# A change to a kernel

A Trainium2 kernel in Tile. Each change is traced through the code before it is run; then its result is given, and at the end why.

## The inputs

From the reference program:

~~~python
D_MODEL = 1024
BATCH = 1
SEQ = 512
DEPTH = 1
CHUNK = 64
Q_BLOCK = 128
EPS = 1e-6
D_MIX = D_MODEL
M_HEADS = 4
M_WIDTH = D_MIX // 2
M_HEAD_DIM = M_WIDTH // M_HEADS
CONV_WIDTH = 4
A_HEADS = 4
A_WIDTH = D_MIX - M_WIDTH
A_HEAD_DIM = A_WIDTH // A_HEADS
A_QK_DIM = A_HEAD_DIM // 2
IN_SIZES = (2 * M_WIDTH, M_WIDTH, M_WIDTH, M_HEADS, M_HEADS, A_WIDTH, A_WIDTH, A_WIDTH)
IN_COLS = sum(IN_SIZES)
IN_SPLITS = tuple(int(s) for s in np.cumsum(IN_SIZES)[:-1])
N_GROUPS = 4
EXPERTS_PER_GROUP = 8
N_EXPERTS = N_GROUPS * EXPERTS_PER_GROUP
TOP_K = 2
D_EXPERT = D_MODEL // 2
MOE_BLOCK = 256
PLE_DIM = 256
MIX_WIDTH = D_MODEL
POOL_WIDTH = MIX_WIDTH // 2
POOL_WINDOWS = (2, 4, 8, 16)
N_POOL_GROUPS = len(POOL_WINDOWS)
POOL_GROUP = POOL_WIDTH // N_POOL_GROUPS
HEAD_DIM = 64
ATTN_WIDTH = MIX_WIDTH - POOL_WIDTH
N_Q_HEADS = ATTN_WIDTH // HEAD_DIM
N_KV_HEADS = 2
GQA_GROUP = N_Q_HEADS // N_KV_HEADS
KV_WIDTH = N_KV_HEADS * HEAD_DIM
WINDOW = 128
BLOCK = 128
def setup_inputs(seed=0):
    out = dict(first_inputs(seed))
    for name, value in second_inputs(seed + 1).items():
        if name != "x":
            out[name + "_2"] = value
    return out
def setup_inputs(seed=0):
    import zlib
    import numpy as np
    out = dict(_drawn_inputs(seed))
    spreads = {}
    factors = {'norm1_w': 2.843,
     'b_igate': 64.0,
     'conv_b': 4.494,
     'm_norm_w': 3.349,
     'q_norm_w': 5.755,
     'k_norm_w': 4.75,
     'lambda_q1': 5.272,
     'a_norm_w': 3.881,
     'norm2_w': 3.847,
     'b_group': 6.177,
     'b_expert': 4.472,
     'attn_sinks_2': 200.0,
     'ln1_b_2': 2.889,
     'ln2_b_2': 3.154,
     'b_ple_gate_2': 8.0}
    for name, (base, spread) in spreads.items():
        noise = np.random.default_rng([zlib.crc32(name.encode()), seed]).standard_normal(out[name].shape)
        drawn = base * np.exp(spread * noise) if base else spread * noise
        out[name] = __import__('jax').numpy.asarray(drawn.astype(out[name].dtype))
    for name, factor in factors.items():
        out[name] = (out[name] * factor).astype(out[name].dtype)
    return out
~~~

## The kernel

This version passes the check below. Parts that the changes do not touch are left out, as marked.

~~~python
import math
from contextlib import ExitStack
import concourse.bass as bass
import concourse.tile as tile
from concourse import mybir
from concourse._compat import with_exitstack
F32 = mybir.dt.float32
F32R = mybir.dt.float32r
I32 = mybir.dt.int32
U32 = mybir.dt.uint32
AF = mybir.ActivationFunctionType
ALU = mybir.AluOpType
AX = mybir.AxisListType
PSUM = bass.MemoryType.PSUM
S, D = 512, 1024
NT = 4
EPS = 1e-6
BIG = 1e30
WB = 2112
LAMBDA_INIT = 0.8 - 0.6 * math.exp(0.0)
@with_exitstack
def hybrid_moe_block(ctx: ExitStack, tc: tile.TileContext, A, out):
    nc = tc.nc
    V, P, T, G = nc.vector, nc.scalar, nc.tensor, nc.gpsimd
    def bcast(ap, n, offset=0):
        return bass.AP(tensor=ap.tensor, offset=ap.offset + offset, ap=[[0, 128], [1, n]])
    const = ctx.enter_context(tc.tile_pool(name="const", bufs=1))
    small = ctx.enter_context(tc.tile_pool(name="small", bufs=4))
    big = ctx.enter_context(tc.tile_pool(name="big", bufs=3))
    psp = ctx.enter_context(tc.tile_pool(name="psp", bufs=2, space=PSUM))
    slots = ctx.enter_context(tc.tile_pool(name="slots", bufs=1, side="right"))
    NSLOT = 11
    RO = (10, 0, 1, 2, 4, 3, 5, 6, 7, 8, 9)
    def slot(i, dt=F32):
        return slots.tile([128, WB], dt, name=f"slot{i}", tag=f"s{i}")
    cur = {"raw": (0, 1), "hi": (2, 3), "lo": (4, 5), "n": 0}
    NPS = {"mm": 3, "sc": 2, "pt": 2, "po": 1}
    def bank(tag, shape=(128, 512)):
        return psp.tile(list(shape), F32, name=f"ps_{tag}", tag=tag, bufs=NPS[tag])
    def big_tile(shape, dt, name):
        return big.tile(shape, dt, name=name, tag="b16", bufs=3)
    def wload(parts, nk, n):
        raw = slot(cur["raw"][cur["n"] % 2])
        rv = raw[:, :nk * n].rearrange("p (k n) -> p k n", k=nk)
        o = 0
        for src, c, *ks in parts:
            if ks:
                nc.sync.dma_start(rv[:, ks[0]:ks[1]], src)
            else:
                nc.sync.dma_start(rv[:, :, o:o + c], src)
                o += c
        return rv
    def wsplit(rv, nk, n):
        hi = slot(cur["hi"][cur["n"] % 2], F32R)
        lo = slot(cur["lo"][cur["n"] % 2], F32R)
        cur["n"] += 1
        hv = hi[:, :nk * n].rearrange("p (k n) -> p k n", k=nk)
        lv = lo[:, :nk * n].rearrange("p (k n) -> p k n", k=nk)
        for h in range(2):
            s = slice(nk // 2 * h, nk // 2 * (h + 1))
            P.activation(hv[:, s], rv[:, s], AF.Copy)
            V.tensor_tensor(lv[:, s], rv[:, s], hv.bitcast(F32)[:, s], op=ALU.subtract)
        return hv, lv
    def wblock(parts, nk=8, n=256):
        return wsplit(wload(parts, nk, n), nk, n)
    def mm3(ps, lh, ll, rh, rl, first=True, last=True):
        seq = list(zip(lh, rh)) + list(zip(lh, rl)) + list(zip(ll, rh))
        for i, (a, b) in enumerate(seq):
            T.matmul(ps, a, b, start=first and i == 0, stop=last and i == len(seq) - 1)
    def rsqrt(dst, xh, n):
        t = small.tile([128, n], I32, name=f"rsi{n}")
        V.tensor_scalar(t, xh.bitcast(I32), 1, None, op0=ALU.logical_shift_right)
        y = small.tile([128, n], F32, name=f"rsy{n}")
        V.tensor_scalar(y.bitcast(I32), t, -1.0, 1593268703.0, op0=ALU.mult, op1=ALU.add)
        a = small.tile([128, n], F32, name=f"rsa{n}")
# ... lines 76 to 82 left out
    def run_all(*gens):
        gens = [iter(g) for g in gens]
        while gens:
            gens = [g for g in gens if next(g, StopIteration) is not StopIteration]
# ... lines 87 to 89 left out
    pA = es1.enter_context(tc.tile_pool(name="pA", bufs=1))
    esx = ExitStack()
    px = esx.enter_context(tc.tile_pool(name="px", bufs=2))
    xts = []
    n1row = px.tile([128, D], F32, name="n1row", bufs=1)
    for t in range(NT):
        xt = px.tile([128, D], F32, name="xt", bufs=4)
# ... lines 97 to 100 left out
    def wi(c0, n):
        return [(w_in[:, :, c0:c0 + n], n)]
    C_MV, C_MO, C_G, C_AQ, C_AK, C_AV = 1024, 1536, 2048, 2056, 2568, 3080
    jp = const.tile([128, 128], I32)
    G.iota(jp, pattern=[[1, 128]], base=0, channel_multiplier=-1)
    ident = const.tile([128, 128], F32)
    V.tensor_scalar(ident, jp, 0.0, None, op0=ALU.is_equal)
# ... lines 108 to 111 left out
    def half_ms(ss, n, eps):
        ms = small.tile([128, 1], F32, name="ms")
        V.tensor_scalar(ms, ss, 0.5 / n, 0.5 * eps, op0=ALU.mult, op1=ALU.add)
        return ms
    def turn(src, t, dh, dl, nch=8, c0=0):
        for j in range(0, nch, 4):
            pt = bank("pt", (128, 4, 128))
            for c in range(4):
                T.transpose(pt[:, c], src[:, (j + c) * 128:(j + c + 1) * 128], ident)
            ts = slice(t * 128, (t + 1) * 128)
            P.activation(dh[:, c0 + j:c0 + j + 4, ts], pt, AF.Copy)
            V.tensor_tensor(dl[:, c0 + j:c0 + j + 4, ts], pt, dh.bitcast(F32)[:, c0 + j:c0 + j + 4, ts], op=ALU.subtract)
    for t in range(NT):
        xn = px.tile([128, D], F32, name="xn")
        ss = small.tile([128, 1], F32, name="ss")
        P.activation(xn, xts[t], AF.Square, accum_out=ss)
        rs = small.tile([128, 1], F32, name="rs")
        rsqrt(rs, half_ms(ss, D, EPS), 1)
        V.scalar_tensor_tensor(xn, xts[t], rs, n1row, op0=ALU.mult, op1=ALU.mult)
# ... lines 131 to 134 left out
    wk = es1.enter_context(tc.tile_pool(name="wk", bufs=2, reuse_waits="tile"))
    tri_incl = pA.tile([128, 128], F32)
    V.tensor_scalar(tri_incl, jp, 0.0, None, op0=ALU.is_ge)
    tri_strict = const.tile([128, 128], F32)
    V.tensor_scalar(tri_strict, jp, 0.0, None, op0=ALU.is_gt)
    ones = const.tile([128, 128], F32)
    V.memset(ones, 1.0)
    maskadd = pA.tile([128, 128], F32)
    V.tensor_scalar(maskadd, jp, 0.0, -BIG, op0=ALU.is_lt, op1=ALU.mult)
    NR = 56
    vrow = pA.tile([NR, 128], F32)
    VC = {}
# ... lines 147 to 157 left out
    cols = const.tile([128, NR], F32)
    def col(nm, i=0):
        c = VC[nm] + i
        return cols[:, c:c + 1]
    lam4 = pA.tile([128, 4, 64], F32)
    for i, nm in enumerate(("lambda_q1", "lambda_k1", "lambda_q2", "lambda_k2")):
        G.dma_start(lam4[:, i], bcast(A[nm], 64))
    gb = pA.tile([128, 8], F32)
    G.dma_start(gb[:, 0:4], bcast(A["b_igate"], 4))
    G.dma_start(gb[:, 4:8], bcast(A["b_fgate"], 4))
    mnw = pA.tile([128, 128], F32)
    G.dma_start(mnw, bcast(A["m_norm_w"], 128))
    anw = pA.tile([128, 128], F32)
# ... lines 171 to 174 left out
    neglam = const.tile([128, 1], F32)
    le = small.tile([128, 2], F32, name="le")
    lj = small.tile([128, 64], F32, name="lj")
# ... lines 178 to 180 left out
    lx = small.tile([128, 2], F32, name="lx")
    P.activation(lx, le, AF.Exp)
    V.scalar_tensor_tensor(neglam, lx[:, 1:2], LAMBDA_INIT, lx[:, 0:1], op0=ALU.subtract, op1=ALU.subtract)
    wqk = const.tile([128, 1], F32)
    V.scalar_tensor_tensor(wqk, col("q_norm_w"), 0.125, col("k_norm_w"), op0=ALU.mult, op1=ALU.mult)
    V.tensor_scalar(anw, anw, 1.0 - LAMBDA_INIT, None, op0=ALU.mult)
    def tok_proj(w, t, ncol, c0=0):
        hi, lo = w
        ps = bank("mm")
        ts = slice(t * 128, (t + 1) * 128)
        mm3(ps[:, :ncol], [hTh[:, k, ts] for k in range(8)], [hTl[:, k, ts] for k in range(8)],
            [hi[:, k, c0:c0 + ncol] for k in range(8)], [lo[:, k, c0:c0 + ncol] for k in range(8)])
        return ps
    def feat_proj(w, c0):
        hi, lo = w
        ps = bank("mm")
        mm3(ps, [hi[:, k, c0:c0 + 128] for k in range(8)], [lo[:, k, c0:c0 + 128] for k in range(8)],
            [hTh[:, k] for k in range(8)], [hTl[:, k] for k in range(8)])
        return ps
    mv1 = slot(10)[:, :NT * 4 * 129].rearrange("p (t h d) -> p t h d", t=NT, h=4)
    gpre = pA.tile([128, NT, 8], F32)
# ... lines 202 to 205 left out
    def qk_slab(hd, i):
        if hd not in qks:
            qks[hd] = slot(6 + hd)
        return qks[hd][:, i * S:(i + 1) * S]
    def hm_slab(chunk, i):
        pr = (chunk // 2 + 2) % 4
        if pr not in hms:
            hms[pr] = slot(6 + pr, F32R)
        j = 2 * (chunk % 2) + i
        return hms[pr][:, j * S:(j + 1) * S]
    def qk_units(c0, b, is_k, blk=None):
        blk = blk or wblock(wi(c0 + 256 * b, 256))
        qn = []
        for t in range(NT):
            ps = tok_proj(blk, t, 256)
            sq = wk.tile([128, 256], F32, name="sq")
            P.activation(sq, ps[:, :256], AF.Square)
            q = wk.tile([128, 4, 64], F32, name="qn", bufs=5)
            P.activation(q, ps[:, :256].rearrange("p (g d) -> p g d", g=4), AF.Copy)
            ss = small.tile([128, 4], F32, name="qss")
            V.tensor_reduce(ss, sq.rearrange("p (g d) -> p g d", g=4), axis=AX.X, op=ALU.add)
            ms = small.tile([128, 4], F32, name="qms")
            V.tensor_scalar(ms, ss, 0.5 / 64, 0.5 * EPS, op0=ALU.mult, op1=ALU.add)
            rs = small.tile([128, 4], F32, name="qrs")
# ... lines 230 to 250 left out
    def copy_units(c0, b, dst):
        blk = wblock(wi(c0 + 256 * b, 256))
        for t in range(NT):
            ps = tok_proj(blk, t, 256)
            dst(t, b, ps[:, :256])
            yield
    def av_dst(t, b, ps):
        P.activation(av[:, t, 256 * b:256 * b + 256], ps, AF.Copy)
    def mv_dst(t, b, ps):
        P.activation(mv1[:, t, 2 * b:2 * b + 2, :128], ps.rearrange("p (h d) -> p h d", h=2), AF.Copy)
    def mo_units(b):
        n = 256 if b == 0 else 264
        blk = wblock(wi(C_MO + 256 * b, n), n=n)
        for t in range(NT):
            ps = tok_proj(blk, t, n)
            th = wk.tile([128, 256], F32, name="sq")
            P.activation(th, ps[:, :256], AF.Tanh, scale=0.5)
            if b:
                V.tensor_tensor(gpre[:, t], ps[:, 256:264], gb, op=ALU.add)
            V.tensor_scalar(tsg[:, t, 256 * b:256 * b + 256], th, 1.0, None, op0=ALU.add)
            yield
    def diff_units(h):
        po = bank("po", (128, NT, 128))
        r0s = small.tile([128, NT], F32, name="r0s")
        for t in range(NT):
            L = (t + 1) * 128
            ts = slice(t * 128, t * 128 + 128)
            nm = small.tile([128, 2], F32, name="nm")
            sm = small.tile([128, 2], F32, name="sm")
            p = []
            for c in range(2):
# ... lines 282 to 287 left out
                pc = wk.tile([128, S], F32, name=f"p{c}")
# ... lines 289 to 291 left out
            rr = small.tile([128, 2], F32, name="rr")
            V.reciprocal(rr, sm)
            V.tensor_copy(r0s[:, t:t + 1], rr[:, 0:1])
            cc = small.tile([128, 1], F32, name="cc")
# ... lines 296 to 300 left out
            aT = wk.tile([128, 4, 128], F32, name="aT")
# ... lines 302 to 304 left out
        o = wk.tile([128, NT, 128], F32, name="oh")
# ... lines 306 to 309 left out
    def norm_turn(o, wrow, eps, chunk):
        sq = wk.tile([128, NT, 128], F32, name="nsq", bufs=1)
        P.activation(sq, o, AF.Square)
        ss = small.tile([128, NT], F32, name="qss")
        V.tensor_reduce(ss, sq, axis=AX.X, op=ALU.add)
        ms = small.tile([128, NT], F32, name="qms")
        V.tensor_scalar(ms, ss, 0.5 / 128, 0.5 * eps, op0=ALU.mult, op1=ALU.add)
        rs = small.tile([128, NT], F32, name="qrs")
        rsqrt(rs, ms, NT)
        pt = bank("pt", (128, 4, 128))
# ... lines 320 to 322 left out
        ptf = pt.rearrange("p a b -> p (a b)")
# ... lines 324 to 326 left out
        V.tensor_tensor(hmTl[chunk], ptf, hmTh[chunk].bitcast(F32), op=ALU.subtract)
    gcol = pA.tile([128, NT, 4], F32)
    em = pA.tile([128, NT, 4], F32)
    mrow_d = tc.dram_tile([4, S], F32, name="mrow_d")
    def gates():
        gi = gpre[:, :, 0:4]
        gf = gpre[:, :, 4:8]
        gt = pA.tile([128, 6, NT, 4], F32, name="gt")
# ... lines 335 to 343 left out
        V.tensor_tensor(gcol, gi, pF, op=ALU.subtract)
# ... lines 345 to 348 left out
        grow = wk.tile([4, S], F32, name="p0")
        V.tensor_copy(grow, pg)
        Mrow = wk.tile([4, S], F32, name="p1")
        V.tensor_tensor_scan(Mrow, grow, grow, 0.0, op0=ALU.max, op1=ALU.max)
# ... lines 353 to 359 left out
    def mlstm_proj_units(h):
        blk = wblock([(w_in[:, :, h * 128:(h + 1) * 128], 128), (w_in[:, :, 512 + h * 128:512 + (h + 1) * 128], 128)])
        for i in range(2):
            ps = feat_proj(blk, 128 * i)
            ch = 4 * i + h
            y = wk.tile([128, S], F32, name=f"mqk{i}", bufs=2)
# ... lines 366 to 370 left out
            th = wk.tile([128, S], F32, name="cth", bufs=1)
# ... lines 372 to 375 left out
    def mlstm_units(h):
        q, k = mqk[h, 0], mqk[h, 1]
        MB = wk.tile([128, S], F32, name="MB", bufs=2)
        nc.sync.dma_start(MB, bass.AP(tensor=mrow_d.tensor, offset=mrow_d.offset + h * S, ap=[[0, 128], [1, S]]))
        V.tensor_scalar(MB, MB, -1.0, None, op0=ALU.mult)
        dm = wk.tile([128, 4, 128], F32, name="dm", bufs=1)
        V.tensor_tensor(dm, MB.rearrange("p (a b) -> p a b", a=4),
                        maskadd[:, None, :].to_broadcast([128, 4, 128]), op=ALU.add)
        PT = []
        for j in range(NT):
            n = S - 128 * j
            d = wk.tile([128, n], F32, name=f"D{j}", bufs=1)
# ... lines 388 to 395 left out
        o = wk.tile([128, NT, 128], F32, name="oh")
        for t in range(NT):
# ... lines 398 to 400 left out
            da = small.tile([128, 1], F32, name="da")
            V.tensor_scalar(da, pn[:, 128:129], -1.0, em[:, t, h:h + 1], op0=ALU.mult, op1=ALU.max)
            V.tensor_scalar(da, pn[:, 128:129], da, None, op0=ALU.max)
            rd = small.tile([128, 1], F32, name="rd")
# ... lines 405 to 427 left out
    def wo_tile(w, ws, ks, t, c0, n):
        ps = bank("mm")
        ts = slice(t * 128, (t + 1) * 128)
        mm3(ps[:, :n], [hmTh[k][:, ts] for k in ks], [hmTl[k][:, ts] for k in ks],
            [w[0][:, i, ws:ws + n] for i in range(len(ks))], [w[1][:, i, ws:ws + n] for i in range(len(ks))])
        xs = x1[:, t, c0:c0 + n]
        V.tensor_tensor(xs, ps[:, :n], xs, op=ALU.add)
    def woA_units():
        for b in range(4):
            w = wblock([(w_out[:, 4:8, 256 * b:256 * b + 256], 256, 0, 4), (w_out[:, 0:2, 256 * b:256 * b + 256], 256, 4, 6)],
                       nk=6, n=256)
            for t in range(NT):
                wo_tile(w, 0, (4, 5, 6, 7, 0, 1), t, 256 * b, 256)
                yield
    run_all(mlstm_units(2), mlstm_proj_units(3))
    nc.sync.dma_start(x1, x_in)
    run_all(mlstm_units(3), woA_units())
    woB = wblock([(w_out[:, 2:4], D)], nk=2, n=D)
    es1.close()
    wg_d = A["w_gate"].rearrange("o e (k p) n -> (o e) p k n", p=128)
    wu_d = A["w_up"].rearrange("o e (k p) n -> (o e) p k n", p=128)
    wd_d = A["w_down"].rearrange("o e (k p) n -> (o e) p k n", p=128)
    chunk_src = []
    for pr in range(16):
        for src in (wg_d, wu_d):
            for kh in range(2):
                for e in (2 * pr, 2 * pr + 1):
                    chunk_src.append(src[e, :, 4 * kh:4 * kh + 4, :])
        for nh in range(2):
            for e in (2 * pr, 2 * pr + 1):
                chunk_src.append(wd_d[e, :, :, 512 * nh:512 * nh + 512])
    chunks = []
    def load_chunks(upto):
        while len(chunks) < min(upto, len(chunk_src)):
            i = len(chunks)
            c = slot(RO[i % NSLOT])[:, :2048].rearrange("p (k n) -> p k n", k=4)
            nc.sync.dma_start(c, chunk_src[i])
            chunks.append(c)
    es_rt = ExitStack()
    prt = es_rt.enter_context(tc.tile_pool(name="prt", bufs=1, reuse_waits="tile"))
    es2 = ExitStack()
    pR = es2.enter_context(tc.tile_pool(name="pR", bufs=2, reuse_waits="tile"))
    wr = prt.tile([128, 8, 36], F32, name="wr")
    G.dma_start(wr[:, :, 0:4], A["w_group"].rearrange("o (k p) n -> p (o k) n", p=128))
    G.dma_start(wr[:, :, 4:36], A["w_expert"].rearrange("o (k p) n -> p (o k) n", p=128))
    rb = prt.tile([128, 36], F32, name="rb")
    G.dma_start(rb[:, 0:4], bcast(A["b_group"], 4))
    G.dma_start(rb[:, 4:36], bcast(A["b_expert"], 32))
    pin = prt.tile([128, NT, 256], F32, name="pin")
    G.dma_start(pin, A["p_2"].rearrange("a b (t p) c -> p (a b t) c", p=128))
    for k in range(8):
        V.tensor_scalar(wr[:, k], wr[:, k], col("norm2_w", k), None, op0=ALU.mult)
    ioti = pR.tile([128, 256], I32, name="ioti", bufs=1)
    G.iota(ioti, pattern=[[1, 256]], base=0, channel_multiplier=0)
    io256 = prt.tile([128, 256], F32, name="io256")
    G.tensor_copy(io256, ioti)
    iogi = pR.tile([128, 4, 8], I32, name="iogi", bufs=1)
    G.iota(iogi, pattern=[[1, 4], [0, 8]], base=0, channel_multiplier=0)
    iog = prt.tile([128, 32], F32, name="iog")
    G.tensor_copy(iog, iogi.rearrange("p a b -> p (a b)"))
    lg = prt.tile([128, NT, 40], F32, name="lg")
    G.memset(lg, -3.0e38)
    g8 = prt.tile([128, NT, 8], F32, name="g8")
    e8 = prt.tile([128, NT, 8], F32, name="e8")
    ef = prt.tile([128, NT, 2], F32, name="ef")
    oh = prt.tile([128, NT, 2, 32], F32, name="oh_e")
    tot = prt.tile([128, NT, 32], F32, name="tot")
    rk = prt.tile([128, NT, 2], F32, name="rk")
    slotn = prt.tile([128, NT, 2], F32, name="slotn")
    wt = prt.tile([128, NT, 2], F32, name="wt")
    h2h = big_tile([128, NT, D], F32R, "h2h")
    h2l = big_tile([128, NT, D], F32R, "h2l")
    def one_hot(oh_, sl, t, n):
        o = prt.tile([128, 256], F32, name="o1", bufs=2)
        V.tensor_scalar(o[:, :n], io256[:, :n], sl[:, t, 0:1], None, op0=ALU.is_equal)
        V.scalar_tensor_tensor(oh_[:, t, :n], io256[:, :n], sl[:, t, 1:2], o[:, :n], op0=ALU.is_equal, op1=ALU.add)
    def group_hot():
        return prt.tile([128, NT, 256], F32R, name="ohp", bufs=1)
    def route_tile(t):
        xr = x1[:, t]
        s2 = small.tile([128, 2], F32, name="s2")
        for j in range(2):
            sq = pR.tile([128, 512], F32, name="sq2")
            P.activation(sq, xr[:, 512 * j:512 * j + 512], AF.Square, accum_out=s2[:, j:j + 1])
        hT = pR.tile([128, 8, 128], F32, name="h2T")
        for j in range(2):
            pt = bank("pt", (128, 4, 128))
            for c in range(4):
                T.transpose(pt[:, c], xr[:, (4 * j + c) * 128:(4 * j + c + 1) * 128], ident)
            P.activation(hT[:, 4 * j:4 * j + 4], pt, AF.Copy)
        ss = small.tile([128, 1], F32, name="ss")
        V.tensor_tensor(ss, s2[:, 0:1], s2[:, 1:2], op=ALU.add)
        rs = small.tile([128, 1], F32, name="rs")
# ... lines 521 to 527 left out
        gix = small.tile([128, 8], U32, name="gix")
        V.max_index(gix, g8[:, t], lg[:, t, 0:8])
        gf_ = small.tile([128, 1], F32, name="gixf")
        V.tensor_copy(gf_, gix[:, 0:1])
        el = small.tile([128, 32], F32, name="el")
# ... lines 533 to 535 left out
        eix = small.tile([128, 8], U32, name="eix")
# ... lines 537 to 544 left out
        oj = small.tile([128, 2, 32], F32, name="oj")
        V.tensor_tensor(oj, oh[:, t], pc[:, None, :].to_broadcast([128, 2, 32]), op=ALU.mult)
        V.tensor_reduce(rk[:, t], oj, axis=AX.X, op=ALU.add)
        far = small.tile([128, 2], F32, name="far")
        V.tensor_scalar(far, rk[:, t], 64.0, -65536.0, op0=ALU.is_ge, op1=ALU.mult)
        near = small.tile([128, 2], F32, name="near")
        V.scalar_tensor_tensor(near, ef[:, t], 64.0, rk[:, t], op0=ALU.mult, op1=ALU.add)
        V.tensor_tensor(slotn[:, t], near, far, op=ALU.add)
        one_hot(hot0, slotn, t, 256)
        P.activation(h2h[:, t], xr, AF.Copy, scale=rs)
        if t < NT - 1:
            h2 = pR.tile([128, D], F32, name="h2", bufs=1)
            P.activation(h2, xr, AF.Copy, scale=rs)
            G.tensor_tensor(h2l[:, t], h2, h2h.bitcast(F32)[:, t], op=ALU.subtract)
        else:
            for j in (0, 512):
                V.scalar_tensor_tensor(h2l[:, t, j:j + 512], xr[:, j:j + 512], rs, h2h.bitcast(F32)[:, t, j:j + 512],
                                       op0=ALU.mult, op1=ALU.subtract)
    hot0 = group_hot()
    load_chunks(NSLOT)
    for t in range(NT):
        wo_tile(woB, 0, (2, 3), t, 0, 512)
        wo_tile(woB, 512, (2, 3), t, 512, 512)
        route_tile(t)
    es2.close()
    es3 = ExitStack()
    mp = es3.enter_context(tc.tile_pool(name="mp", bufs=2, reuse_waits="tile"))
    def evict_x(xT, j, ps, nb, n):
        if (j // nb) % 2:
            w = cols[:, VC["norm2_w"] + j:VC["norm2_w"] + j + nb, None]
            V.tensor_tensor(xT[:, j:j + nb, :n], ps, w.to_broadcast([128, nb, n]), op=ALU.mult)
        else:
            for c in range(nb):
                P.activation(xT[:, j + c, :n], ps[:, c], AF.Copy, scale=col("norm2_w", j + c))
    def dispatch(oh_, n, by_tile=False):
        xT = mp.tile([128, 8, 256], F32, name="xT", bufs=1)
        nb = 512 // n
        def part(ps, j, c, t):
            ds_ = slice((j + c) * 128, (j + c) * 128 + 128)
            for i, hh in enumerate((h2h, h2l)):
                T.matmul(ps[:, c], hh[:, t, ds_], oh_[:, t, :n],
                         start=i == 0 and t == 0 and (c == 0 or not by_tile), stop=i == 1 and t == NT - 1,
                         skip_group_check=by_tile)
        if by_tile:
            pss = [bank(b, (128, nb, n)) for b in ("mm", "mm", "mm", "po")]
            for t in range(NT):
                for j in range(4):
                    for c in range(nb):
                        part(pss[j], nb * j, c, t)
            for j in range(4):
                evict_x(xT, nb * j, pss[j], nb, n)
            return xT
        for j in range(0, 8, nb):
            ps = bank("pt", (128, nb, n))
# ... lines 599 to 601 left out
            evict_x(xT, j, ps, nb, n)
        return xT
    def turn_hot(oh_, c0, n):
        pt = bank("pt", (128, NT, 128))
        for t in range(NT):
            T.transpose(pt[:n, t], oh_.bitcast(F32)[:, t, c0:c0 + n], ident)
        oT = mp.tile([128, NT, 128], F32R, name="oT", bufs=2)
        P.activation(oT[:n], pt[:n], AF.Copy)
        return oT
    def expert_rows(xT, c0, n, hot, wsrc):
        ne = n // 64
        gu = []
        for m in range(2):
            ps = bank("mm")
            for kh in range(2):
                for k in range(4):
                    for e in range(ne):
                        T.matmul(ps[64 * e:64 * e + 64], xT[:, 4 * kh + k, c0 + 64 * e:c0 + 64 * e + 64],
                                 wsrc(m, kh, e, k),
                                 start=kh == 0 and k == 0, stop=kh == 1 and k == 3, skip_group_check=True)
            gu.append(ps)
        oT, ws = hot()
        sl = mp.tile([128, 512], F32, name="sl", bufs=1)
        P.activation(sl[:n], gu[0][:n], AF.Silu)
        V.tensor_tensor(sl[:n], sl[:n], gu[1][:n], op=ALU.mult)
        pt = bank("pt", (128, 4, 128))
        for c in range(4):
            T.transpose(pt[:, c, :n], sl[:n, c * 128:(c + 1) * 128], ident[:n, :n])
        hT = mp.tile([128, 4, 128], F32, name="hT", bufs=1)
        P.activation(hT[:, :, :n], pt[:, :, :n], AF.Copy)
        for nh in range(2):
            ps = bank("mm")
            for k in range(4):
                for e in range(ne):
                    T.matmul(ps[64 * e:64 * e + 64], hT[:, k, 64 * e:64 * e + 64], wsrc(2, nh, e, k),
                             start=k == 0, stop=k == 3, skip_group_check=True)
            yh = mp.tile([128, 512], F32R, name="yh", bufs=2)
            yl = mp.tile([128, 512], F32R, name="yl", bufs=2)
            P.activation(yh[:n], ps[:n], AF.Copy, scale=ws[:n])
            V.scalar_tensor_tensor(yl[:n], ps[:n], ws[:n], yh.bitcast(F32)[:n], op0=ALU.mult, op1=ALU.subtract)
            for t in range(NT):
                pc = bank("sc")
                T.matmul(pc, oT[:n, t], yh[:n], start=True, stop=False)
                T.matmul(pc, oT[:n, t], yl[:n], start=False, stop=True)
                xs = x1[:, t, 512 * nh:512 * nh + 512]
                V.tensor_tensor(xs, pc, xs, op=ALU.add)
    xT = dispatch(hot0, 256, by_tile=True)
    gw = prt.tile([128, NT, 8], F32, name="gw")
# ... lines 650 to 657 left out
    wd = prt.tile([128, NT, 2, 32], F32, name="wd")
    V.tensor_tensor(wd, oh, wt[:, :, :, None].to_broadcast([128, NT, 2, 32]), op=ALU.mult)
    V.tensor_tensor(wd[:, :, 0], wd[:, :, 0], wd[:, :, 1], op=ALU.add)
    wds = prt.tile([128, NT, 32, 2], F32R, name="wds")
    V.tensor_copy(wds[:, :, :, 0], wd[:, :, 0])
    V.tensor_tensor(wds[:, :, :, 1], wd[:, :, 0], wds.bitcast(F32)[:, :, :, 0], op=ALU.subtract)
    def slot_weights(oh_, c0, pr):
        pw = bank("po", (128, 4))
        for t in range(NT):
            T.matmul(pw, oh_[:, t, c0:c0 + 128], wds[:, t, 2 * pr:2 * pr + 2].rearrange("p e i -> p (e i)"),
                     start=t == 0, stop=t == NT - 1)
        ws = mp.tile([128, 1], F32, name="ws", bufs=3)
        for e in range(2):
            V.tensor_reduce(ws[64 * e:64 * e + 64], pw[64 * e:64 * e + 64, 2 * e:2 * e + 2], axis=AX.X, op=ALU.add)
        return ws
    def overflow():
# ... lines 674 to 676 left out
        novi = prt.tile([128, 32], I32, name="novi")
        V.tensor_scalar(novi, pcn, 1.0, -1.0, op0=ALU.max, op1=ALU.add)
        V.tensor_scalar(novi, novi, 6, None, op0=ALU.logical_shift_right)
        nov = prt.tile([128, 32], F32, name="nov")
        V.tensor_copy(nov, novi)
        oincl = prt.tile([128, 32], F32, name="oincl")
        V.tensor_tensor_scan(oincl, nov, nov, 0.0, op0=ALU.add, op1=ALU.bypass)
        obase = prt.tile([128, 32], F32, name="obase")
        V.tensor_tensor(obase, oincl, nov, op=ALU.subtract)
        novt = prt.tile([1, 1], I32, name="novt")
        V.tensor_copy(novt, oincl[0:1, 31:32])
        n_over = nc.values_load(novt[0:1, 0:1], min_val=0, max_val=15)
        with tc.If(n_over > 0):
            rki = prt.tile([128, NT, 2], I32, name="rki")
            V.tensor_copy(rki, rk)
            rqi = prt.tile([128, 2, NT, 2], I32, name="rqi")
            V.tensor_scalar(rqi[:, 0], rki, 6, None, op0=ALU.logical_shift_right)
            V.tensor_scalar(rqi[:, 1], rki, 63, None, op0=ALU.bitwise_and)
            rq = prt.tile([128, 2, NT, 2], F32, name="rq")
            V.tensor_copy(rq, rqi)
            osl = prt.tile([128, NT, 2], F32, name="osl")
            for t in range(NT):
                oj = small.tile([128, 2, 32], F32, name="oj")
                V.tensor_tensor(oj, oh[:, t], obase[:, None, :].to_broadcast([128, 2, 32]), op=ALU.mult)
                b0 = small.tile([128, 2], F32, name="ob0")
                V.tensor_reduce(b0, oj, axis=AX.X, op=ALU.add)
                q0 = small.tile([128, 2], F32, name="q0")
# ... lines 704 to 706 left out
                V.tensor_tensor(b0, b0, rq[:, 1, t], op=ALU.add)
                V.tensor_tensor(osl[:, t], b0, q0, op=ALU.subtract)
            ce = prt.tile([1, 16, 32], F32, name="oce")
            V.tensor_tensor(ce, io256[0:1, :16, None].to_broadcast([1, 16, 32]),
                            oincl[0:1, None, :].to_broadcast([1, 16, 32]), op=ALU.is_ge)
            oe = prt.tile([1, 16], F32, name="oe")
            V.tensor_reduce(oe, ce, axis=AX.X, op=ALU.add)
            oei = prt.tile([1, 16], I32, name="oei")
            V.tensor_scalar(oei, oe, 31.0, None, op0=ALU.min)
            oetab = tc.dram_tile([16, 1], I32, name="oetab")
            with nc.allow_non_contiguous_dma(reason="a small table"):
                nc.sync.dma_start(oetab.rearrange("b o -> o b"), oei)
            with tc.For_i(0, n_over, 1) as i:
                ei = prt.tile([1, 1], I32, name="lei")
                nc.sync.dma_start(ei, oetab[bass.ds(i, 1)])
                ev = nc.sync.value_load(ei[0:1, 0:1], min_val=0, max_val=31)
                oh_ = group_hot()
                pw = bank("po", (128, 2))
                for t in range(NT):
                    one_hot(oh_, osl, t, 64)
                    for c in range(2):
                        o = prt.tile([128, 256], F32, name="o1", bufs=2)
                        V.tensor_scalar(o[:, :64], io256[:, :64], osl[:, t, c:c + 1], None, op0=ALU.is_equal)
                        T.matmul(pw[:64, 0:1], o[:, :64], wt[:, t, c:c + 1], start=t == 0 and c == 0,
                                 stop=t == NT - 1 and c == 1)
                ws = mp.tile([128, 1], F32, name="ws", bufs=3)
                V.tensor_copy(ws[:64], pw[:64, 0:1])
                xT = dispatch(oh_, 64)
                oT = turn_hot(oh_, 0, 64)
                def wsrc(m, half, e, k):
                    w = mp.tile([128, 512], F32, name="lw", bufs=2)
                    src = (wg_d, wu_d, wd_d)[m][bass.ds(ev, 1)].rearrange("e p k n -> p (e k) n")
                    nc.sync.dma_start(w, src[:, 4 * half + k] if m < 2 else src[:, k, 512 * half:512 * half + 512])
                    return w
                expert_rows(xT, 0, 64, lambda: (oT, ws), wsrc)
                V.tensor_scalar(osl, osl, -64.0, None, op0=ALU.add)
    for g in range(8):
        if g:
            oh_ = group_hot()
            sl = small.tile([128, NT, 2], F32, name="slp")
# ... lines 747 to 752 left out
        for i in range(2):
            pr = 2 * g + i
            def wsrc(m, half, e, k):
                c = 12 * pr + 4 * m + 2 * half
                if e == 0 and k == 0:
                    load_chunks(c + NSLOT)
                return chunks[c + e][:, k]
            def hot():
                return turn_hot(oh_, 128 * i, 128), slot_weights(oh_, 128 * i, pr)
            expert_rows(xT, 128 * i, 128, hot, wsrc)
        if g == 0:
            overflow()
    es3.close()
    cur.update(raw=(RO[5], RO[6]), hi=(RO[7], RO[8]), lo=(RO[9], RO[10]), n=0)
    w_in2 = A["w_in_2"].rearrange("o (k p) n -> p (o k) n", p=128)
    def wi2(*spans):
        return wblock([(w_in2[:, :, a:b], b - a) for a, b in spans])
    ple = tc.dram_tile([S, D], F32, name="ple")
    pw_h, pw_l = wblock([(A["w_ple_2"].rearrange("o (k p) n -> p (o k) n", p=128), D)], nk=2, n=D)
    kv = wi2((1024, 1280))
    pT = slot(RO[0], F32R)[:, :4 * S].rearrange("p (i k s) -> p i k s", i=2, k=2)
    for k in range(2):
        pt = bank("pt", (128, 4, 128))
        for t in range(NT):
            T.transpose(pt[:, t], pin[:, t, k * 128:(k + 1) * 128], ident)
        ptf = pt.rearrange("p a b -> p (a b)")
        P.activation(pT[:, 0, k], ptf, AF.Copy)
        V.tensor_tensor(pT[:, 1, k], ptf, pT.bitcast(F32)[:, 0, k], op=ALU.subtract)
    es_rt.close()
    es_y = ExitStack()
    py = es_y.enter_context(tc.tile_pool(name="py", bufs=2, reuse_waits="tile"))
    for t in range(NT):
        ts = slice(t * 128, (t + 1) * 128)
        pst = py.tile([128, D], F32, name="pst")
        for h in range(2):
            ps = bank("mm")
            hs = slice(512 * h, 512 * h + 512)
            mm3(ps, [pT[:, 0, k, ts] for k in range(2)], [pT[:, 1, k, ts] for k in range(2)],
                [pw_h[:, k, hs] for k in range(2)], [pw_l[:, k, hs] for k in range(2)])
            P.activation(pst[:, hs], ps, AF.Copy, scale=0.5)
        nc.scalar.dma_start(ple[ts], pst)
    es_y.close()
    h_h = big_tile([128, 8, S], F32R, "h_h")
    h_l = big_tile([128, 8, S], F32R, "h_l")
    def tok3(w, t, ncol, c0=0):
        hi, lo = w
        ps = bank("mm")
        ts = slice(t * 128, (t + 1) * 128)
        mm3(ps[:, :ncol], [h_h[:, k, ts] for k in range(8)], [h_l[:, k, ts] for k in range(8)],
            [hi[:, k, c0:c0 + ncol] for k in range(8)], [lo[:, k, c0:c0 + ncol] for k in range(8)])
        return ps
    def feat3(w, c0, ps=None, a=0, b=S):
        hi, lo = w
        ps = ps or bank("mm")
        mm3(ps[:, a:b], [hi[:, k, c0:c0 + 128] for k in range(8)], [lo[:, k, c0:c0 + 128] for k in range(8)],
            [h_h[:, k, a:b] for k in range(8)], [h_l[:, k, a:b] for k in range(8)])
        return ps
    def quad(i):
        return slot(i, F32R)[:, :4 * S].rearrange("p (c s) -> p c s", c=4)
    yTh = quad(RO[1]), quad(RO[2])
    yTl = quad(RO[3]), quad(RO[4])
    es6 = ExitStack()
    pa = es6.enter_context(tc.tile_pool(name="pa", bufs=2, reuse_waits="tile"))
    scr = pa.tile([128, NT, 2, 256], F32, name="sc")
    ndi = scr.bitcast(I32)[:, 0, 0]
    G.iota(ndi, pattern=[[1, 256]], base=-128, channel_multiplier=-1)
# ... lines 819 to 822 left out
    V.tensor_tensor(ob, ob, ob2, op=ALU.add)
    bias = slot(RO[0])[:, :2048].rearrange("p (c g j) -> p c g j", c=4, g=2)
    for c in range(4):
        for g in range(2):
            V.scalar_tensor_tensor(bias[:, c, g], nd, 2.0 ** -(4 * g + c + 1), ob, op0=ALU.mult, op1=ALU.add)
    sink = pa.tile([128, 2, 4], F32, name="sink", bufs=1)
    nc.scalar.dma_start(sink.rearrange("p a b -> p (a b)"), bcast(A["attn_sinks_2"], 8))
    wp = pa.tile([128, 4, 128], F32, name="wp", bufs=1)
    nc.scalar.dma_start(wp, A["w_pool_2"].rearrange("o g c d -> c (o g) d"))
    cnt = pa.tile([128, 16], I32, name="cnt", bufs=1)
    G.iota(cnt, pattern=[[1, 16]], base=1, channel_multiplier=0)
    cfix = pa.tile([128, 5, 16], F32, name="cfix", bufs=1)
# ... lines 835 to 838 left out
    kT = [pa.tile([128, S], F32, name=f"kT{g}", bufs=1) for g in range(2)]
    vv = pa.tile([128, NT, 128], F32, name="vv", bufs=1)
    ya = pa.tile([128, NT, 512], F32, name="ya", bufs=1)
    pads = [pa.tile([128, 16 + S], F32, name=f"pad{i}", bufs=1) for i in range(3)]
# ... lines 843 to 846 left out
    def swa_units(c, qT):
        sc = pa.tile([128, NT, 2, 256], F32, name="sc")
        mx = small.tile([128, NT, 2], F32, name="wmx")
        for n in range(NT):
            j0 = 0 if n else 128
            for g in range(2):
                ps = bank("sc")
                T.matmul(ps[:, j0:256], qT[:, n * 128:(n + 1) * 128], kT[g][:, (n - 1) * 128 + j0:(n + 1) * 128],
                         start=True, stop=True)
                V.scalar_tensor_tensor(sc[:, n, g, j0:], ps[:, j0:256], 0.125, bias[:, c, g, j0:],
                                       op0=ALU.mult, op1=ALU.add)
            V.tensor_reduce(mx[:, n], sc[:, n, :, j0:], axis=AX.X, op=ALU.max)
# ... lines 859 to 861 left out
        V.tensor_tensor(mx, mx, sk, op=ALU.max)
        nm = small.tile([128, NT, 2], F32, name="wnm")
        V.tensor_scalar(nm, mx, -1.0, None, op0=ALU.mult)
        es_ = small.tile([128, NT, 2], F32, name="wes")
        V.tensor_tensor(es_, nm, sk, op=ALU.add)
        P.activation(es_, es_, AF.Exp)
        sm = small.tile([128, NT, 2], F32, name="wsm")
        po = bank("po", (128, NT, 2, 64))
        for n in range(NT):
# ... lines 871 to 873 left out
            eT = pa.tile([128, 2, 2, 128], F32, name="eT")
# ... lines 875 to 889 left out
        V.tensor_tensor(sm, sm, es_, op=ALU.add)
        rr = small.tile([128, NT, 2], F32, name="wrr")
# ... lines 892 to 896 left out
    def pool_group(g, ps):
# ... lines 898 to 906 left out
        dT = pa.tile([128, S], F32, name="dT", bufs=1)
# ... lines 908 to 914 left out
    def q_units(b):
        q0 = 512 + 128 * b
        w = wi2(*[(q0 + 256 * g + 64 * c, q0 + 256 * g + 64 * c + 64) for c in range(2) for g in range(2)])
        for c in range(2):
            ps = feat3(w, 128 * c)
            qT = pa.tile([128, S], F32, name="qT")
            P.activation(qT, ps, AF.Copy)
            qTs[2 * b + c] = qT
            yield
    def u_units(b):
        w = wi2((256 * b, 256 * b + 256))
        for c in range(2):
            ps = feat3(w, 128 * c)
            pool_group(2 * b + c, ps)
            yield
    for t in range(NT):
        turn(x1[:, t], t, h_h, h_l)
        ps = tok3(kv, t, 128, 128)
        V.tensor_copy(vv[:, t], ps[:, :128])
    ps = feat3(kv, 0)
# ... lines 935 to 938 left out
    ALPHA = 2.0 ** 0.25
    def wo2_block(r0, nh):
        return wblock([(w_out2[:, r0:r0 + 4, 512 * nh:512 * nh + 512], 512)], nk=4, n=512)
    def wo2_tile(w, ks, t, nh):
        ps = bank("mm")
        ts = slice(t * 128, (t + 1) * 128)
        mm3(ps, [yTh[k // 4][:, k % 4, ts] for k in ks], [yTl[k // 4][:, k % 4, ts] for k in ks],
            [w[0][:, i] for i in range(4)], [w[1][:, i] for i in range(4)])
        xs = x1[:, t, 512 * nh:512 * nh + 512]
        if ks[0] == 0:
            V.scalar_tensor_tensor(xs, xs, ALPHA, ps, op0=ALU.mult, op1=ALU.add)
        else:
            V.tensor_tensor(xs, ps, xs, op=ALU.add)
    def wo2A_units():
        for nh in range(2):
            w = wo2_block(0, nh)
            for t in range(NT):
                wo2_tile(w, (0, 1, 2, 3), t, nh)
                yield
# ... lines 958 to 961 left out
    for n in range(NT):
        turn(ya[:, n], n, yTh[1], yTl[1], nch=4)
    es6.close()
    es7 = ExitStack()
    pv = es7.enter_context(tc.tile_pool(name="pv", bufs=2, reuse_waits="tile"))
    def row(nm):
        t = pv.tile([128, D], F32, name="row")
        nc.scalar.dma_start(t, bcast(A[nm], D))
        return t
    bst = [const.tile([128, 2, 6], F32, name=f"bst{t}") for t in range(NT)]
    def ln_stats(t, h):
        V.bn_stats(bst[t][:, h], x1[:, t, 512 * h:512 * h + 512])
    def layer_norm(t, gr, br):
        mv = small.tile([128, 2], F32, name="bmv")
        V.bn_aggr(mv, bst[t])
        ve = small.tile([128, 1], F32, name="ms")
        V.tensor_scalar(ve, mv[:, 1:2], 0.5, 0.5e-5, op0=ALU.mult, op1=ALU.add)
        rs = small.tile([128, 1], F32, name="rs")
        rsqrt(rs, ve, 1)
        V.scalar_tensor_tensor(x1[:, t], x1[:, t], mv[:, 0:1], gr, op0=ALU.subtract, op1=ALU.mult)
        V.scalar_tensor_tensor(x1[:, t], x1[:, t], rs, br, op0=ALU.mult, op1=ALU.add)
    gr, br = row("ln1_g_2"), row("ln1_b_2")
# ... lines 984 to 991 left out
    w_ff2 = A["w_ff2_2"].rearrange("o (g k p) n -> p (o g) k n", p=128, k=8)
    es7.close()
    es7 = ExitStack()
    pf = es7.enter_context(tc.tile_pool(name="pf", bufs=2, reuse_waits="tile"))
    pv = pf
    for hf in range(2):
        qs = [pf.tile([128, 4, S], F32R, name=f"fq{i}", bufs=1) for i in range(3)] + [quad(RO[i]) for i in range(5)]
        fh = [qs[2 * (i // 4)][:, i % 4] for i in range(16)]
        fl = [qs[2 * (i // 4) + 1][:, i % 4] for i in range(16)]
        def ff1_out(i, ps):
            r = pf.tile([128, S], F32, name="fr")
            P.activation(r, ps, AF.Relu)
            V.tensor_tensor(r, ps, r, op=ALU.mult)
            P.activation(fh[i], r, AF.Copy)
            V.tensor_tensor(fl[i], r, fh[i].bitcast(F32), op=ALU.subtract)
        for b in range(8):
            c0 = 2048 * hf + 256 * b
            w = wblock([(w_ff1[:, :, c0:c0 + 256], 256)])
            if hf == 0 and b == 0:
                ps2 = [bank("mm"), bank("mm")]
                for a in (0, 256):
                    for c in range(2):
# ... lines 1014 to 1021 left out
        for nb in range(4):
            cs = slice(256 * nb, 256 * nb + 256)
            last = hf == 1 and nb == 3
            pss = [bank("mm"), bank("mm"), bank("sc"), bank("sc")]
            ws = {}
            def ff2(t, kg):
                hi, lo = ws[kg]
                ts = slice(t * 128, (t + 1) * 128)
                mm3(pss[t][:, :256], [fh[8 * kg + k][:, ts] for k in range(8)], [fl[8 * kg + k][:, ts] for k in range(8)],
                    [hi[:, k, :256] for k in range(8)], [lo[:, k, :256] for k in range(8)],
                    first=kg == 0, last=kg == 1)
            def done(t):
                xs = x1[:, t, cs]
                if hf == 0:
                    V.scalar_tensor_tensor(xs, xs, ALPHA, pss[t][:, :256], op0=ALU.mult, op1=ALU.add)
                else:
                    V.tensor_tensor(xs, xs, pss[t][:, :256], op=ALU.add)
                    if nb % 2:
                        ln_stats(t, nb // 2)
            for kg in range(2):
                ws[kg] = wblock([(w_ff2[:, 2 * hf + kg, :, cs], 256)])
                if not last:
                    for t in range(NT):
# ... lines 1045 to 1055 left out
    pv = es8.enter_context(tc.tile_pool(name="pz", bufs=2, reuse_waits="tile"))
    bg = row("b_ple_gate_2")
    pl = [pv.tile([128, D], F32, name=f"pl{t}", bufs=1) for t in range(NT)]
# ... lines 1059 to 1062 left out
    for b in range(4):
        cs = slice(256 * b, 256 * b + 256)
        w = wblock([(w_pg[:, :, cs], 256)])
        for t in range(NT):
            ps = tok3(w, t, 256)
            z = pv.tile([128, 256], F32, name="z", bufs=4)
# ... lines 1069 to 1074 left out
_INS = ["x", "norm1_w", "w_in", "b_igate", "b_fgate", "conv_w", "conv_b", "m_norm_w", "q_norm_w", "k_norm_w",
# ... lines 1076 to 1079 left out
def kernel(**inputs):
# ... lines 1081 to 1085 left out
    for name in _INS:
        a = _np.ascontiguousarray(inputs[name])
        arrays[f"in_{name}_dram"] = a
        aps[name] = nc.dram_tensor(f"in_{name}_dram", a.shape, mybir.dt.from_np(a.dtype), kind="ExternalInput").ap()
    out = nc.dram_tensor("out_0_dram", (1, S, D), F32, kind="ExternalOutput").ap()
# ... lines 1091 to 1095 left out
~~~

## The check

Each version is built for the chip and then run in the instruction-level simulator with its race detector on. The run must end, and the outputs must be finite and agree with the reference within bounds. A version can fail by a data race, a semaphore race, a deadlock, NaN or inf, wrong values, a read of memory that it has not written, or a refusal by the build. The simulator fills memory that was never written with NaN and refuses most reads of bytes that still belong to an earlier tile. Tile gives a tile its slot at its first write; tiles of one tag take their slots in the order in which the code first writes them, while other ready work may be reordered; a deadlock over slots is found when the kernel is built.

## Change 1, to the kernel above

~~~diff
--- before.py
+++ after.py
@@ -457,11 +457,16 @@
             for e in (2 * pr, 2 * pr + 1):
                 chunk_src.append(wd_d[e, :, :, 512 * nh:512 * nh + 512])
     chunks = []
-    def load_chunks(upto):
-        while len(chunks) < min(upto, len(chunk_src)):
-            i = len(chunks)
-            c = slot(RO[i % NSLOT])[:, :2048].rearrange("p (k n) -> p k n", k=4)
-            nc.sync.dma_start(c, chunk_src[i])
+    ring = []
+    G_PLE = 4
+    cap = [24 * G_PLE + NSLOT - 3]
+    def next_slot(what, dt=F32):
+        ring.append(what)
+        return slot(RO[(len(ring) - 1) % NSLOT], dt)
+    def load_chunks(at):
+        while len(chunks) < min(cap[0], len(chunk_src)) and (len(ring) < NSLOT or ring[-NSLOT] < at):
+            c = next_slot(len(chunks))[:, :2048].rearrange("p (k n) -> p k n", k=4)
+            nc.sync.dma_start(c, chunk_src[len(chunks)])
             chunks.append(c)
     es_rt = ExitStack()
     prt = es_rt.enter_context(tc.tile_pool(name="prt", bufs=1, reuse_waits="tile"))
@@ -475,6 +480,8 @@
     G.dma_start(rb[:, 4:36], bcast(A["b_expert"], 32))
     pin = prt.tile([128, NT, 256], F32, name="pin")
     G.dma_start(pin, A["p_2"].rearrange("a b (t p) c -> p (a b t) c", p=128))
+    praw = prt.tile([128, 2, D], F32, name="praw")
+    G.dma_start(praw, A["w_ple_2"].rearrange("o (k p) n -> p (o k) n", p=128))
     for k in range(8):
         V.tensor_scalar(wr[:, k], wr[:, k], col("norm2_w", k), None, op0=ALU.mult)
     ioti = pR.tile([128, 256], I32, name="ioti", bufs=1)
@@ -561,7 +568,7 @@
                 V.scalar_tensor_tensor(h2l[:, t, j:j + 512], xr[:, j:j + 512], rs, h2h.bitcast(F32)[:, t, j:j + 512],
                                        op0=ALU.mult, op1=ALU.subtract)
     hot0 = group_hot()
-    load_chunks(NSLOT)
+    load_chunks(0)
     for t in range(NT):
         wo_tile(woB, 0, (2, 3), t, 0, 512)
         wo_tile(woB, 512, (2, 3), t, 512, 512)
@@ -740,7 +747,33 @@
                     return w
                 expert_rows(xT, 0, 64, lambda: (oT, ws), wsrc)
                 V.tensor_scalar(osl, osl, -64.0, None, op0=ALU.add)
+    ple = tc.dram_tile([S, D], F32, name="ple")
+    def ple_rows():
+        cap[0] = len(chunk_src)
+        wv = [next_slot(-1, F32R)[:, :2 * D].rearrange("p (k n) -> p k n", k=2) for _ in range(2)]
+        P.activation(wv[0], praw, AF.Copy)
+        V.tensor_tensor(wv[1], praw, wv[0].bitcast(F32), op=ALU.subtract)
+        pT = next_slot(-1, F32R)[:, :4 * S].rearrange("p (i k s) -> p i k s", i=2, k=2)
+        for k in range(2):
+            pt = bank("pt", (128, 4, 128))
+            for t in range(NT):
+                T.transpose(pt[:, t], pin[:, t, k * 128:(k + 1) * 128], ident)
+            ptf = pt.rearrange("p a b -> p (a b)")
+            P.activation(pT[:, 0, k], ptf, AF.Copy)
+            V.tensor_tensor(pT[:, 1, k], ptf, pT.bitcast(F32)[:, 0, k], op=ALU.subtract)
+        for t in range(NT):
+            ts = slice(t * 128, (t + 1) * 128)
+            for h in range(2):
+                ps = bank("mm")
+                hs = slice(512 * h, 512 * h + 512)
+                mm3(ps, [pT[:, 0, k, ts] for k in range(2)], [pT[:, 1, k, ts] for k in range(2)],
+                    [wv[0][:, k, hs] for k in range(2)], [wv[1][:, k, hs] for k in range(2)])
+                pst = mp.tile([128, 512], F32, name="pst", bufs=1)
+                P.activation(pst, ps, AF.Copy, scale=0.5)
+                nc.scalar.dma_start(ple[ts, hs], pst)
     for g in range(8):
+        if g == G_PLE:
+            ple_rows()
         if g:
             oh_ = group_hot()
             sl = small.tile([128, NT, 2], F32, name="slp")
@@ -755,7 +788,7 @@
             def wsrc(m, half, e, k):
                 c = 12 * pr + 4 * m + 2 * half
                 if e == 0 and k == 0:
-                    load_chunks(c + NSLOT)
+                    load_chunks(c)
                 return chunks[c + e][:, k]
             def hot():
                 return turn_hot(oh_, 128 * i, 128), slot_weights(oh_, 128 * i, pr)
@@ -763,35 +796,13 @@
         if g == 0:
             overflow()
     es3.close()
-    cur.update(raw=(RO[5], RO[6]), hi=(RO[7], RO[8]), lo=(RO[9], RO[10]), n=0)
+    es_rt.close()
+    FR = [RO[(len(ring) + i) % NSLOT] for i in range(NSLOT)]
+    cur.update(raw=(FR[0], FR[1]), hi=(FR[2], FR[3]), lo=(FR[4], FR[5]), n=0)
     w_in2 = A["w_in_2"].rearrange("o (k p) n -> p (o k) n", p=128)
     def wi2(*spans):
         return wblock([(w_in2[:, :, a:b], b - a) for a, b in spans])
-    ple = tc.dram_tile([S, D], F32, name="ple")
-    pw_h, pw_l = wblock([(A["w_ple_2"].rearrange("o (k p) n -> p (o k) n", p=128), D)], nk=2, n=D)
     kv = wi2((1024, 1280))
-    pT = slot(RO[0], F32R)[:, :4 * S].rearrange("p (i k s) -> p i k s", i=2, k=2)
-    for k in range(2):
-        pt = bank("pt", (128, 4, 128))
-        for t in range(NT):
-            T.transpose(pt[:, t], pin[:, t, k * 128:(k + 1) * 128], ident)
-        ptf = pt.rearrange("p a b -> p (a b)")
-        P.activation(pT[:, 0, k], ptf, AF.Copy)
-        V.tensor_tensor(pT[:, 1, k], ptf, pT.bitcast(F32)[:, 0, k], op=ALU.subtract)
-    es_rt.close()
-    es_y = ExitStack()
-    py = es_y.enter_context(tc.tile_pool(name="py", bufs=2, reuse_waits="tile"))
-    for t in range(NT):
-        ts = slice(t * 128, (t + 1) * 128)
-        pst = py.tile([128, D], F32, name="pst")
-        for h in range(2):
-            ps = bank("mm")
-            hs = slice(512 * h, 512 * h + 512)
-            mm3(ps, [pT[:, 0, k, ts] for k in range(2)], [pT[:, 1, k, ts] for k in range(2)],
-                [pw_h[:, k, hs] for k in range(2)], [pw_l[:, k, hs] for k in range(2)])
-            P.activation(pst[:, hs], ps, AF.Copy, scale=0.5)
-        nc.scalar.dma_start(ple[ts], pst)
-    es_y.close()
     h_h = big_tile([128, 8, S], F32R, "h_h")
     h_l = big_tile([128, 8, S], F32R, "h_l")
     def tok3(w, t, ncol, c0=0):
@@ -809,8 +820,8 @@
         return ps
     def quad(i):
         return slot(i, F32R)[:, :4 * S].rearrange("p (c s) -> p c s", c=4)
-    yTh = quad(RO[1]), quad(RO[2])
-    yTl = quad(RO[3]), quad(RO[4])
+    yTh = quad(FR[7]), quad(FR[8])
+    yTl = quad(FR[9]), quad(FR[10])
     es6 = ExitStack()
     pa = es6.enter_context(tc.tile_pool(name="pa", bufs=2, reuse_waits="tile"))
     scr = pa.tile([128, NT, 2, 256], F32, name="sc")
@@ -821,7 +832,7 @@
     V.tensor_scalar(ob, nd, 0.0, -BIG, op0=ALU.is_gt, op1=ALU.mult)
     V.tensor_scalar(ob2, nd, -128.0, -BIG, op0=ALU.is_le, op1=ALU.mult)
     V.tensor_tensor(ob, ob, ob2, op=ALU.add)
-    bias = slot(RO[0])[:, :2048].rearrange("p (c g j) -> p c g j", c=4, g=2)
+    bias = slot(FR[6])[:, :2048].rearrange("p (c g j) -> p c g j", c=4, g=2)
     for c in range(4):
         for g in range(2):
             V.scalar_tensor_tensor(bias[:, c, g], nd, 2.0 ** -(4 * g + c + 1), ob, op0=ALU.mult, op1=ALU.add)
@@ -995,7 +1006,7 @@
     pf = es7.enter_context(tc.tile_pool(name="pf", bufs=2, reuse_waits="tile"))
     pv = pf
     for hf in range(2):
-        qs = [pf.tile([128, 4, S], F32R, name=f"fq{i}", bufs=1) for i in range(3)] + [quad(RO[i]) for i in range(5)]
+        qs = [pf.tile([128, 4, S], F32R, name=f"fq{i}", bufs=1) for i in range(3)] + [quad(FR[6 + i]) for i in range(5)]
         fh = [qs[2 * (i // 4)][:, i % 4] for i in range(16)]
         fl = [qs[2 * (i // 4) + 1][:, i % 4] for i in range(16)]
         def ff1_out(i, ps):
~~~

### Trace

1. The diff, hunk by hunk.
   - The `load_chunks` hunk replaces an index rule with a `ring` list, `next_slot`, `G_PLE = 4` and `cap[0]` = 24*4+11-3 = 104. It touches tags `s0`..`s10`.
   - `praw` is a new `prt` tile [128, 2, 1024] F32, loaded by `G.dma_start`.
   - `load_chunks(NSLOT)` becomes `load_chunks(0)`, and `load_chunks(c + NSLOT)` becomes `load_chunks(c)`.
   - `ple_rows` is new. It takes three ring slots, `pt` and `mm` banks, and `pst` in `mp` (2 KiB, one buffer), and writes DRAM `ple`. It is called at `g == 4`.
   - The old PLE block and pool `py` are removed, and `es_rt.close()` moves up.
   - `FR` replaces `RO` in `cur`, `yTh`, `yTl`, `bias` and `qs`.

2. Does the first fill match? `len(ring) < NSLOT` admits entries 0..10. Then `ring[-11]` is 0 and `0 < 0` is false. Eleven chunks go to RO[0]..RO[10], as before.

3. Does the steady rule match before the PLE step? At `load_chunks(c)` the loop goes on while the oldest entry is below c, so chunk c-1's slot receives chunk c+10. The old bound `c + NSLOT` also ended at chunk c+10. For c=2, `ring[-11]` is 0, then 1, then 2, so chunks 11 and 12 are loaded. The chunk order (4m+2kh+e, then 8+2nh+e) agrees with `12 * pr + 4 * m + 2 * half`.

4. The middle trip is g=3, pr=7, where the last c is 84+8+2 = 94. Without the cap, chunk 104 would be loaded over chunk 93. `cap[0]` = 104 stops after chunk 103, which replaced chunk 92. The ring holds 104 entries and the oldest is 93. The three `next_slot(-1, ...)` calls therefore take the slots of 93, 94 and 95. All three were read by pr=7's down matmuls, traced earlier, so the takeover waits only on earlier work.

5. Is a chunk missing after the PLE step? The ring is now 96..103, -1, -1, -1. At c=96 the test `96 < 96` is false, and `chunks[96]` and `chunks[97]` exist. At c=98, chunks 104 and 105 replace 96 and 97. At c=104, entries 102 and 103 pass, then the three -1 entries, then 104 stops the loop. Loading has reached chunk 114 = c+10, and every indexed chunk is present. The -1 slots are overwritten only by loads traced after all the matmuls of `ple_rows`, so Tile orders those loads behind the reads. No load after the PLE step needs a slot whose reader is traced later, so no cycle over slots appears there.

6. The last trip: `cap[0]` = 192, and at c=190 all 192 chunks have been loaded. The ring has 195 entries, and 195 mod 11 = 8, so `FR` begins at RO[8], the oldest slot. FR[0..5] hold raw/hi/lo, FR[6] holds `bias` and FR[7..10] hold the yT quads. These are disjoint and cover all 11. `quad(FR[6 + i])` for i = 0..4 takes the five non-weight slots, as the five RO[0..4] quads did. Any use of `RO` in left-out lines is not visible.

7. Does the parity of `cur["n"]` break something? Formerly the PLE block was n=0 and `kv` n=1; now `kv` is n=0. Blocks of one parity are still two calls apart, so the lifetime of a block stays at two. In `ff2`, `ws[0]` and `ws[1]` are consecutive and land on different parities. This closes.

8. Are the operands in `ple_rows` legal and written? `praw` is filled by a DMA long before g=4, and Tile makes the activation wait. `wv[0]` is [128, 2, 1024] F32R within 2112 words, like `praw`. `wv[1]` is written by VectorE from `praw` and `wv[0].bitcast(F32)`, both in SBUF at partition 0, so the quadrant warning does not apply. `pT` is written fully: i in {0,1}, k in {0,1}, 512 tokens each. `pin` lives in `prt`, still open. The matmuls pair F32R with F32R, 512 fp32 columns, one bank.

9. PSUM: `bank("mm")` rotates over three buffers and each is read by one activation. Each group has its own bank, with `start` on its first matmul; the Trainium skill's PSUM page says that this clears the bits for the bank, so earlier expert results do not leak in. `pt` holds four transposes, as in the old block. The total of banks is unchanged at 3+2+2+1 = 8.

10. `pst` is [128, 512] with one buffer. The second activation waits for the first store to finish reading. Store and activation share the ACT queue in traced order, store first, so there is no cycle. `ple[ts, hs]` covers 4 x 2 blocks, all [512, 1024]. `ple` is read in the final stage, in left-out lines, under the same name; the DRAM tile's write is traced before it. The scale 0.5 is preserved.

11. Pool nesting: `prt` is opened, `pR` opened and closed, `mp` opened and closed, then `es_rt` closed. The order is last in, first out. `mp` is bound before `ple_rows` runs. After the close nothing printed reads `pin` or `praw`.

12. Does the space fit at the MoE peak? In bytes per partition:
    - Slots: 11*2112*4 = 92,928. `big`: 3*16,384 = 49,152.
    - `prt`, printed tiles with the overflow ones, old: wr 1,152, rb 160, pin 4,096, io256 1,024, iog 128, lg 640, g8 and e8 256, ef/rk/slotn/wt 128, oh 1,024, tot 512, o1 2,048, ohp 4,096, gw 128, wd and wds 2,048, overflow 2,944 = 20,384. With `praw` 8,192: 28,576.
    - `mp`: xT 8,192, oT 4,096, sl 2,048, hT 2,048, yh and yl 8,192, ws 96, lw 4,096 = 28,768. With `pst`: 30,816.
    - `const`: about 2,600. `small`: about 36 tags at 128 plus lj 1,024, el 512 and oj 1,024, about 7,170.
    The sum is about 211,240, against 208 KiB = 212,992 (224 less 16 for descriptors, as the Trainium skill's SBUF page says). About 1.7 KiB remain for left-out tiles. Each unseen `small` tag costs 128. The printed lines fit narrowly; the rest cannot be formed.

13. Does `praw` hold up the Pool queue? It waits for tiles of the closed `esx` and `es1` pools, all of whose users are traced before. `wo_tile(woB, ...)` reads the slots, not that memory. No cycle.

14. Weighing. The riskiest access is the takeover of three ring slots between chunks, closed by `cap` = 104, which leaves exactly the spent chunks 93..95 as oldest. The second is the reuse of the -1 slots, closed by their place in the ring. The values, and the shapes of `pT` and `ple`, agree with the old block. The only open matter is the narrow space total, which the printed tiles do not exceed. The forecast is a pass, with a refusal for space as the chief alternative.

Verdict before the run: it passes the check (chance of passing: 77 in 100).

### Result

The version passed the check.

## Why change 1 passed

A near version deadlocked:

~~~text
DeadlockException: Deadlock detected!
Tile ohp_6338 (needed by I-6343, InstTensorScalarPtr from kernel.py::508) is waiting for a slot of tag 'ohp' (without tag= or offset=, a tile's tag is its name) of pool 'prt' (bufs=1); all of that tag's slots are held by ohp_5966.
Tile o1_6347 (needed by I-6348, InstTensorScalarPtr from kernel.py::507) is waiting for a slot of tag 'o1' (without tag= or offset=, a tile's tag is its name) of pool 'prt' (bufs=2); all of that tag's slots are held by o1_6341, o1_6344.
Tile ps_pt_5982 (needed by I-5983, InstMatmult from kernel.py::590) is waiting for a slot of tag 'pt' of pool 'psp' (bufs=2); all of that tag's slots are held by ps_pt_5872, ps_pt_5879.
[cut]
~~~

From that version to this one (the hunks that bear on the fault; 3 others are left out):

~~~diff
--- before.py
+++ after.py
@@ -458,11 +458,13 @@
                 chunk_src.append(wd_d[e, :, :, 512 * nh:512 * nh + 512])
     chunks = []
-    ring = {"n": 0}
-    def next_slot(dt=F32):
-        ring["n"] += 1
-        return slot(RO[(ring["n"] - 1) % NSLOT], dt)
-    def load_chunks(upto):
-        while len(chunks) < min(upto, len(chunk_src)):
-            c = next_slot()[:, :2048].rearrange("p (k n) -> p k n", k=4)
+    ring = []
+    G_PLE = 4
+    cap = [24 * G_PLE + NSLOT - 3]
+    def next_slot(what, dt=F32):
+        ring.append(what)
+        return slot(RO[(len(ring) - 1) % NSLOT], dt)
+    def load_chunks(at):
+        while len(chunks) < min(cap[0], len(chunk_src)) and (len(ring) < NSLOT or ring[-NSLOT] < at):
+            c = next_slot(len(chunks))[:, :2048].rearrange("p (k n) -> p k n", k=4)
             nc.sync.dma_start(c, chunk_src[len(chunks)])
             chunks.append(c)
@@ -748,8 +750,9 @@
     ple = tc.dram_tile([S, D], F32, name="ple")
     def ple_rows():
-        wv = [next_slot(F32R)[:, :2 * D].rearrange("p (k n) -> p k n", k=2) for _ in range(2)]
+        cap[0] = len(chunk_src)
+        wv = [next_slot(-1, F32R)[:, :2 * D].rearrange("p (k n) -> p k n", k=2) for _ in range(2)]
         P.activation(wv[0], praw, AF.Copy)
         V.tensor_tensor(wv[1], praw, wv[0].bitcast(F32), op=ALU.subtract)
-        pT = next_slot(F32R)[:, :4 * S].rearrange("p (i k s) -> p i k s", i=2, k=2)
+        pT = next_slot(-1, F32R)[:, :4 * S].rearrange("p (i k s) -> p i k s", i=2, k=2)
         for k in range(2):
             pt = bank("pt", (128, 4, 128))
@@ -786,5 +789,5 @@
                 c = 12 * pr + 4 * m + 2 * half
                 if e == 0 and k == 0:
-                    load_chunks(c + NSLOT)
+                    load_chunks(c)
                 return chunks[c + e][:, k]
             def hot():
~~~

The riskiest place is where `ple_rows` takes three slots from the ring of eleven between two chunk reads. `cap = [24 * G_PLE + NSLOT - 3]` is 104, so after the load at c = 94 the ring holds chunks 0..103, and the oldest entries are 93, 94 and 95. Their last matmuls are traced before `ple_rows`.

The near version's call of `ple_rows` is not printed; it is taken to stand at the start of g = 4 too, and another group's start would only shift the numbers. There `load_chunks(c + NSLOT)` at c = 94 loads through chunk 104. The next three slots are then those of chunks 94, 95 and 96, and chunk 96 is first read by `expert_rows` at g = 4, after `ple_rows`. So `pT` waits for chunk 96 to be released. The two `pt` banks of `ple_rows`, likely `ps_pt_5872` and `ps_pt_5879`, cannot be emptied into `pT`. The dispatch of g = 4 likely wants `ps_pt_5982`, and without its `xT` the matmuls that would release chunk 96 cannot run. The `ohp` and `o1` waits are likely later links behind that.

After the step, `ring[-NSLOT] < at` lets a chunk replace only a spent entry, and -1 marks the three PLE slots as spent. The deciding rule comes from the code and the message: a slot passes on only after its holder's last reader, and that reader must not depend on the new holder. Such a build deadlock leaves nothing to reach a chip.

The trace in hindsight. The forecast was right. Step 4 decided it: with `cap[0]` = 104 the oldest entries are the spent chunks 93..95. Its remark that chunk 104 would otherwise be loaded over chunk 93 is the near version's state, though the step did not follow that on to chunk 96. Step 5's ring positions, loads through chunk 114 at c = 104, and step 6's 195 mod 11 = 8 recount correctly. Step 12's sum, about 211,240 bytes of about 208 KiB, left the unseen tiles open; the pass shows that the build found room. Step 13 relied partly on left-out lines, such as those that bind `hmTh` and `hmTl`, and step 10 on an unseen read of `ple`; the result is consistent with both.

To carry over. When other tiles are put into a slot ring that is prefetched ahead, count which entries are oldest at that point and check that the last reader of each is traced before the new holder's first write and does not depend on it.
